# Splitting the first two adaLN modulation vectors (shift1, scale1) between VectorE and TensorE in the mixer prologue

A Trainium2 kernel in raw Bass, reviewed for correctness before it was run.

## The reference

~~~python
import jax, jax.numpy as jnp
from jax import lax
import numpy as np
D_MODEL = 1024
BATCH = 1
SEQ = 2048
DEPTH = 1
D_MIX = D_MODEL
D_CONV = D_MIX // 2
D_REC = D_MIX - D_CONV
CONV_WIDTH = 31
REC_EXPAND = 128
REC_HEADS = D_REC // REC_EXPAND
REC_DK = REC_EXPAND
REC_DV = D_REC // REC_HEADS
CHUNK = 64
D_IN = 2 * D_CONV + 4 * D_REC
IN_SPLITS = (D_CONV, 2 * D_CONV, 2 * D_CONV + D_REC, 2 * D_CONV + 2 * D_REC, 2 * D_CONV + 3 * D_REC)
N_GROUPS = 4
EXPERTS_PER_GROUP = 8
N_EXPERTS = N_GROUPS * EXPERTS_PER_GROUP
TOP_K = 2
D_EXPERT = D_MODEL // 4
EXPERT_BLOCK = 128
EPS = 1e-6
kernel_name = "hybrid_conv_hgrn2_hmoe_adaln"
def rms_norm(x, gain):
    xf = x.astype(jnp.float32)
    y = xf * lax.rsqrt(jnp.mean(xf * xf, axis=-1, keepdims=True) + EPS)
    return (y * gain.astype(jnp.float32)).astype(x.dtype)
def layer_norm(x, gain, bias):
    xf = x.astype(jnp.float32)
    mu = jnp.mean(xf, axis=-1, keepdims=True)
    xc = xf - mu
    y = xc * lax.rsqrt(jnp.mean(xc * xc, axis=-1, keepdims=True) + EPS)
    return (y * gain.astype(jnp.float32) + bias.astype(jnp.float32)).astype(x.dtype)
def conv_module(val, gate, dw_kernel, dw_bias, ln_gain, ln_bias):
    u = val * jax.nn.sigmoid(gate)
    u = lax.conv_general_dilated(
        u, dw_kernel[:, None, :].astype(u.dtype), window_strides=(1,),
        padding=[(CONV_WIDTH - 1, 0)],
        dimension_numbers=('NWC', 'WIO', 'NWC'),
        feature_group_count=D_CONV) + dw_bias.astype(u.dtype)
    u = layer_norm(u, ln_gain, ln_bias)
    return jax.nn.silu(u)
def hgrn2(q, f_logit, i, g, lb, norm_gain):
    B, S, _ = q.shape
    N = S // CHUNK
    out_dtype = q.dtype
    f32 = jnp.float32
    qf = jax.nn.silu(q.astype(f32))
    forget = lb + (1.0 - lb) * jax.nn.sigmoid(f_logit.astype(f32))
    k = 1.0 - forget
    log_f = jnp.log(forget)
    def heads(t, d):
        return t.reshape(B, N, CHUNK, REC_HEADS, d).transpose(0, 3, 1, 2, 4)
    qh, kh, lfh = heads(qf, REC_DK), heads(k, REC_DK), heads(log_f, REC_DK)
    vh = heads(i.astype(f32), REC_DV)
    b = jnp.cumsum(lfh, axis=3)
    b_last = b[:, :, :, -1:, :]
    q_dec = qh * jnp.exp(b)
    k_inv = kh * jnp.exp(-b)
    scores = jnp.einsum('bhncd,bhnsd->bhncs', q_dec, k_inv)
    causal = jnp.tril(jnp.ones((CHUNK, CHUNK), dtype=bool))
    scores = jnp.where(causal, scores, 0.0)
    o_intra = jnp.einsum('bhncs,bhnse->bhnce', scores, vh)
    k_end = kh * jnp.exp(b_last - b)
    chunk_state = jnp.einsum('bhncd,bhnce->nbhde', k_end, vh)
    chunk_decay = jnp.exp(b_last[:, :, :, 0, :]).transpose(2, 0, 1, 3)
    def step(state, inp):
        d_state, a = inp
        return state * a[..., None] + d_state, state
    s0 = jnp.zeros((B, REC_HEADS, REC_DK, REC_DV), f32)
    _, s_prev = lax.scan(step, s0, (chunk_state, chunk_decay))
    o_inter = jnp.einsum('bhncd,nbhde->bhnce', q_dec, s_prev)
    o = rms_norm(o_intra + o_inter, norm_gain)
    o = o.transpose(0, 2, 3, 1, 4).reshape(B, S, D_REC)
    return (o * jax.nn.silu(g.astype(f32))).astype(out_dtype)
def hier_moe(h, w_rg, b_rg, w_re, b_re, w_gate, w_up, w_down):
    B, S, D = h.shape
    T = B * S
    dt = h.dtype
    ht = h.reshape(T, D)
    f32 = jnp.float32
    group_p = jax.nn.softmax((ht @ w_rg).astype(f32) + b_rg.astype(f32), axis=-1)
    g_prob, g_idx = lax.top_k(group_p, 1)
    e_logit = ((ht @ w_re).astype(f32) + b_re.astype(f32)).reshape(T, N_GROUPS, EXPERTS_PER_GROUP)
    e_logit = jnp.take_along_axis(e_logit, g_idx[:, :, None], axis=1)[:, 0]
    e_p = jax.nn.softmax(e_logit, axis=-1)
    e_prob, e_local = lax.top_k(e_p, TOP_K)
    e_prob = e_prob / jnp.sum(e_prob, axis=-1, keepdims=True)
    weights = (g_prob * e_prob).reshape(-1)
    expert_ids = (g_idx * EXPERTS_PER_GROUP + e_local).reshape(-1)
    A = T * TOP_K
    token_ids = jnp.arange(A) // TOP_K
    order = jnp.argsort(expert_ids)
    sorted_e = expert_ids[order]
    sorted_tok = token_ids[order]
    counts = jnp.bincount(expert_ids, length=N_EXPERTS)
    padded = (counts + EXPERT_BLOCK - 1) // EXPERT_BLOCK * EXPERT_BLOCK
    pad_end = jnp.cumsum(padded)
    pad_start = pad_end - padded
    start = jnp.cumsum(counts) - counts
    dest = pad_start[sorted_e] + (jnp.arange(A) - start[sorted_e])
    n_rows = -(-A // EXPERT_BLOCK) * EXPERT_BLOCK + N_EXPERTS * EXPERT_BLOCK
    n_blocks = n_rows // EXPERT_BLOCK
    x_pad = jnp.zeros((n_rows, D), dt).at[dest].set(ht[sorted_tok])
    block_start = jnp.arange(n_blocks) * EXPERT_BLOCK
    block_expert = jnp.minimum(jnp.sum(block_start[:, None] >= pad_end[None, :], axis=1), N_EXPERTS - 1)
    def expert_block(args):
        xb, e = args
        hb = jax.nn.silu(xb @ w_gate[e]) * (xb @ w_up[e])
        return hb @ w_down[e]
    y_pad = lax.map(expert_block, (x_pad.reshape(n_blocks, EXPERT_BLOCK, D), block_expert))
    y_sorted = y_pad.reshape(n_rows, D)[dest] * weights[order][:, None].astype(dt)
    out = jnp.zeros((T, D), dt).at[sorted_tok].add(y_sorted)
    return out.reshape(B, S, D)
def setup_inputs(seed: int = 0) -> dict:
    key = jax.random.key(seed)
    ks = jax.random.split(key, 24)
    nrm = jax.random.normal
    f32 = jnp.float32
    L, D = DEPTH, D_MODEL
    return {
        "x": nrm(ks[0], (BATCH, SEQ, D), f32),
        "c": nrm(ks[1], (BATCH, D), f32),
        "w_ada": nrm(ks[2], (L, D, 6 * D), f32) * (0.5 * D ** -0.5),
        "b_ada": nrm(ks[3], (L, 6 * D), f32) * 0.01,
        "g_pre_mix": 1.0 + 0.01 * nrm(ks[4], (L, D), f32),
        "g_post_mix": 1.0 + 0.01 * nrm(ks[5], (L, D), f32),
        "w_in": nrm(ks[6], (L, D, D_IN), f32) * D ** -0.5,
        "dw_kernel": nrm(ks[7], (L, CONV_WIDTH, D_CONV), f32) * CONV_WIDTH ** -0.5,
        "dw_bias": nrm(ks[8], (L, D_CONV), f32) * 0.01,
        "conv_ln_gain": 1.0 + 0.01 * nrm(ks[9], (L, D_CONV), f32),
        "conv_ln_bias": nrm(ks[10], (L, D_CONV), f32) * 0.01,
        "lb_logits": nrm(ks[11], (L + 1, D_REC), f32) * 0.1,
        "rec_norm_gain": 1.0 + 0.01 * nrm(ks[12], (L, REC_DV), f32),
        "w_out": nrm(ks[13], (L, D_MIX, D), f32) * D_MIX ** -0.5,
        "g_pre_ffn": 1.0 + 0.01 * nrm(ks[14], (L, D), f32),
        "g_post_ffn": 1.0 + 0.01 * nrm(ks[15], (L, D), f32),
        "w_router_group": nrm(ks[16], (L, D, N_GROUPS), f32) * D ** -0.5,
        "b_router_group": nrm(ks[17], (L, N_GROUPS), f32) * 0.01,
        "w_router_expert": nrm(ks[18], (L, D, N_EXPERTS), f32) * D ** -0.5,
        "b_router_expert": nrm(ks[19], (L, N_EXPERTS), f32) * 0.01,
        "w_gate": nrm(ks[20], (L, N_EXPERTS, D, D_EXPERT), f32) * D ** -0.5,
        "w_up": nrm(ks[21], (L, N_EXPERTS, D, D_EXPERT), f32) * D ** -0.5,
        "w_down": nrm(ks[22], (L, N_EXPERTS, D_EXPERT, D), f32) * D_EXPERT ** -0.5,
    }
def reference(x, c, w_ada, b_ada, g_pre_mix, g_post_mix, w_in, dw_kernel, dw_bias,
              conv_ln_gain, conv_ln_bias, lb_logits, rec_norm_gain, w_out, g_pre_ffn,
              g_post_ffn, w_router_group, b_router_group, w_router_expert, b_router_expert,
              w_gate, w_up, w_down):
    cond = jax.nn.silu(c)
    lb_table = jnp.cumsum(jax.nn.softmax(lb_logits.astype(jnp.float32), axis=0), axis=0)
    for l in range(DEPTH):
        mod = (cond @ w_ada[l] + b_ada[l])[:, None, :]
        sh1, sc1, gt1, sh2, sc2, gt2 = jnp.split(mod, 6, axis=-1)
        h = rms_norm(x, g_pre_mix[l]) * (1.0 + sc1) + sh1
        proj = h @ w_in[l]
        cv, cg, q, f, i, g = jnp.split(proj, IN_SPLITS, axis=-1)
        y_conv = conv_module(cv, cg, dw_kernel[l], dw_bias[l], conv_ln_gain[l], conv_ln_bias[l])
        y_rec = hgrn2(q, f, i, g, lb_table[l], rec_norm_gain[l])
        y = jnp.concatenate([y_conv, y_rec], axis=-1) @ w_out[l]
        x = x + gt1 * rms_norm(y, g_post_mix[l])
        h = rms_norm(x, g_pre_ffn[l]) * (1.0 + sc2) + sh2
        y = hier_moe(h, w_router_group[l], b_router_group[l], w_router_expert[l],
                     b_router_expert[l], w_gate[l], w_up[l], w_down[l])
        x = x + gt2 * rms_norm(y, g_post_ffn[l])
    return x
_drawn_inputs = setup_inputs
def setup_inputs(seed=0):
    import zlib
    import numpy as np
    out = dict(_drawn_inputs(seed))
    spreads = {}
    factors = {'g_post_mix': 3.306,
     'dw_bias': 2.996,
     'conv_ln_gain': 3.862,
     'conv_ln_bias': 3.623,
     'lb_logits': 3.434,
     'rec_norm_gain': 3.389,
     'g_post_ffn': 8.0,
     'b_router_expert': 2.958}
    for name, (base, spread) in spreads.items():
        noise = np.random.default_rng([zlib.crc32(name.encode()), seed]).standard_normal(out[name].shape)
        drawn = base * np.exp(spread * noise) if base else spread * noise
        out[name] = __import__('jax').numpy.asarray(drawn.astype(out[name].dtype))
    for name, factor in factors.items():
        out[name] = (out[name] * factor).astype(out[name].dtype)
    return out
~~~

## The kernel before

This version passed the check below.

Parts that the change does not touch are left out, as marked.

~~~python
import concourse.bass as bass
from concourse import mybir
from contextlib import ExitStack
F32 = mybir.dt.float32
F32R = mybir.dt.float32r
I32 = mybir.dt.int32
U32 = mybir.dt.uint32
BF16 = mybir.dt.bfloat16
ALU = mybir.AluOpType
ACT = mybir.ActivationFunctionType
AX = mybir.AxisListType
P = 128
D = 1024
KD = D // P
SEQ = 2048
DC = 512
NCH = DC // P
NH = 4
CW = 31
HALO = CW - 1
T = 512
NB = SEQ // T
NT = T // P
CH = 64
NTILES = SEQ // P
NG, NEG = 4, 8
NE = NG * NEG
FE = 256
NR = NG + NE
EPS = 1e-6
NBLK = 64
MINBLK = 2 * SEQ // P
WSLOTS = 3
TAB = NBLK + 2
VEC = {}
# ... lines 36 to 41 left out
NVEC = _at
# ... lines 43 to 60 left out
def mixer_phase(nc, ap, c):
    with ExitStack() as ctx:
        sb = lambda n, s, d=F32: ctx.enter_context(nc.sbuf_tensor(n, s, d))
        def sem(n):
            c.mixer_sems.append(ctx.enter_context(nc.semaphore(n)))
            return c.mixer_sems[-1]
        col = lambda n, k: c.cols[:, VEC[n][0] + k:VEC[n][0] + k + 1]
        def overlaid(name, shape):
            with nc.sbuf_tensor(name, shape, F32) as values:
# ... lines 70 to 72 left out
        NSLOT = 3
# ... lines 74 to 100 left out
        bank = [ctx.enter_context(nc.psum_tensor(f"bank{i}", [P, 512], F32)) for i in range(4)]
        pS = ctx.enter_context(nc.psum_tensor("pS", [P, 512], F32))
        pO = ctx.enter_context(nc.psum_tensor("pO", [P, 512], F32))
        bank += [pS, pO]
        pD = ctx.enter_context(nc.psum_tensor("pD", [P, 512], F32))
        pT = ctx.enter_context(nc.psum_tensor("pT", [P, 512], F32))
# ... lines 107 to 142 left out
        CONV_STEPS, MASK_STEPS = NCH * CW + 2 * NCH, 11
# ... lines 144 to 146 left out
        NPIECE = 12
        GATE, Q, FG, VI, GG = DC, 2 * DC, 3 * DC, 4 * DC, 5 * DC
        PIECES = [((j * P, P), (GATE + j * P, P)) for j in range(NCH)]
        PIECES += [((Q + j * P, P), (FG + j * P, P)) for j in range(NH)]
        PIECES += [((VI + j * 256, 256),) for j in range(2)] + [((GG + j * 256, 256),) for j in range(2)]
        AU = 2 * NPIECE
        MODS, ADA_PIECES = 6, 12
# ... lines 154 to 156 left out
        ADA_TURN = {6: 1, 7: 1, 8: 2, 9: 2, 4: 3, 5: 3, 10: 1, 11: 2}
# ... lines 158 to 160 left out
        def load_ada(eng, p):
            m, half = p // 2, p % 2
            eng.dma_start(ada_slot[slot_of(p)], ap["w_ada"][0, half * 512:(half + 1) * 512, m * D:(m + 1) * D]
                          .rearrange("(k p) n -> p k n", p=P)).then_inc(ada_load(p)[0], 16)
        def load_vectors(eng):
            for name in VEC:
                a, b = VEC[name]
                eng.dma_start(tmp[a:b, 0:P], ap[name].rearrange("a (k p) -> (a k) p", p=P)).then_inc(vec_in, 16)
            eng.dma_start(scr[0:CW, 0:DC], ap["dw_kernel"][0]).then_inc(vec_in, 16)
        def win_bytes(t, j):
            per_block = sum(16 * len(PIECES[i]) for i in range(NPIECE) if i % NSLOT == j % NSLOT)
# ... lines 172 to 183 left out
        TILE_WORK = ("y", "r", "l", "ysum", "x1sum", "rin", "ynorm", "x1norm", "logit")
        NEXT_WORK = ("T", "piece", "xsum", "raw", "high", "split", "xnorm", "input", "rest")
        FIRST_WORK = ("ada", "columns", "rows", "bias", "mods", "gains", "row")
        LAST_WORK = ("late", "last", "group", "expert")
# ... lines 188 to 212 left out
        def _(sp):
# ... lines 214 to 218 left out
            def load_piece(t, j):
                wait(sp, proj_ready, t * AU + 2 * (j - NSLOT) + 2)
                if j == 2:
                    sp.wait_ge(xT_ready, (t + 1) * 2 * NT if t > 0 else 4)
                at = 0
                for a, n in PIECES[j]:
# ... lines 225 to 234 left out
                if t > 0:
                    for j in range(2):
                        load_piece(t, j)
                    for i in range(NT):
                        load_x(t, i)
                for j in range(2, NPIECE):
                    load_piece(t, j)
            sp.wait_ge(proj_ready, NB * AU)
            load_ada(sp, 10)
            for s in x1_stored:
                sp.wait_ge(s, 16 * EARLY_ROWS // 2)
            load_residual(sp, ap, c, range(EARLY_ROWS // 2))
            sp.wait_ge(ada_summed, 8)
            load_ada(sp, 11)
        @block.gpsimd
        def _(pool):
            def load_residual(t, w):
                pool.dma_start(xres[:, w % 2], x_d[tile_no(t, w) * P:tile_no(t, w) * P + P, :]).then_inc(res_in[w % 2], 16)
            def clear_y(g):
                pool.dma_start(ap["y"][g * P:(g + 1) * P, :].rearrange("p (a n) -> p a n", n=64),
                               c.zeros[:].unsqueeze(1).to_broadcast([P, D // 64, 64])).then_inc(y_cleared, 16)
            def store(t, ws):
                if t < NB:
                    pool.wait_ge(proj_ready, (t + 1) * AU)
                else:
# ... lines 260 to 294 left out
            ch.step(nc.gpsimd.iota(c.first8[:], [[1, NEG]], base=0, channel_multiplier=0, allow_small_or_imprecise_dtypes=True))
            ch.sync()
            assert ch.n == MASK_STEPS
            pool.dma_start(c.wroute[:, :, 0:NG], ap["w_router_group"][0].rearrange("(k p) n -> p k n", p=P),
                           allow_slow_non_contiguous=True).then_inc(route_in, 16)
            pool.dma_start(c.wroute[:, :, NG:NR],
                           ap["w_router_expert"][0].rearrange("(k p) n -> p k n", p=P)).then_inc(route_in, 16)
            pool.dma_start(c.brow[0:1, 0:NG], ap["b_router_group"]).then_inc(route_in, 16)
            pool.dma_start(c.brow[0:1, NG:NR], ap["b_router_expert"]).then_inc(route_in, 16)
            pool.wait_ge(win_in[1], win_bytes(0, 1))
            pool.wait_ge(ada_summed, 1)
            load_ada(pool, 6)
            pool.wait_ge(ada_summed, 2)
            load_ada(pool, 7)
            pool.wait_ge(ada_summed, 5)
            load_ada(pool, 8)
            for n, p in enumerate((9, 4, 5)):
                pool.wait_ge(ada_used, n + 1)
                load_ada(pool, p)
            pool.wait_ge(ada_summed, 7)
            pool.dma_start(wo[:], ap["w_out"][0].rearrange("(k p) n -> p k n", p=P)).then_inc(wo_in, 16)
            for t in range(NB + 1):
                store(t, [w for w in range(NT) if present("y", (w,), t)])
            for s in x1_stored + xn_stored:
                pool.wait_ge(s, NB * 32)
            pool.wait_ge(y_cleared, (NTILES + 1) * 16)
        @block.tensor
        def _(pe):
            taken = {4: (cols_ready, 1), 5: (cols_ready, 1)}
            def take(kind, i, half, t):
                n = bank_of((kind, i, half), t)
                if n in taken:
                    pe.wait_ge(*taken[n])
                taken[n] = reader((kind, i, half), t)
                return bank[n]
            def turn_in(t, i):
                pe.wait_ge(x_normed, t * NT + i + 1)
                for half in range(2):
# ... lines 333 to 335 left out
                        last = nc.tensor.transpose(out[:, j * P:(j + 1) * P], xt_of(t, i)[:, k * P:(k + 1) * P], c.ident[:])
                    last.then_inc(xT_ready, 1)
            def ada_row(outs, p, first, final):
                for r in range(2):
                    for k in range(4):
                        last = nc.tensor.matmul(outs[r][0:1, :], cond[:, 4 * (p % 2) + k:4 * (p % 2) + k + 1],
                                                ada_slot[slot_of(p)][:, k, r * 512:(r + 1) * 512], start=first and k == 0,
                                                stop=final and k == 3, skip_group_check=True)
                last.then_inc(ada_used, 1)
            def row_to_column(out, j, first):
                return nc.tensor.matmul(out[:, j:j + 1], c.grow[0:1, j * P:(j + 1) * P], c.ones[0:1, 0:1], start=first, stop=True,
                                        skip_group_check=True)
            def late_row():
                pe.wait_ge(*ada_load(7))
                ada_row((pS, pO), 7, True, True)
            def ada_columns(m):
                pe.wait_ge(ada_summed, {0: 2, 1: 4, 3: 5, 2: 7, 5: 9}[m])
                if m == 3:
                    pe.wait_ge(*row_saved(2))
                if m == 2:
                    pe.wait_ge(*row_saved(4))
                    for j in range(KD):
                        last = row_to_column(bank[1], j, True)
                    last.then_inc(ada_cols_done, 1)
                if m == 5:
                    pe.wait_ge(masked, NB * NT)
                out = {2: bank[0][:, 0:KD], 5: pS[:, 0:KD]}.get(m, pT[:, m * KD:(m + 1) * KD])
                for j in range(KD):
                    last = nc.tensor.matmul(out[:, j:j + 1], ada_acc[m][:, j * P:(j + 1) * P],
                                            c.ones[:, 0:1], start=True, stop=m != 3, skip_group_check=True)
                    if m == 3:
                        last = row_to_column(out, j, False)
                last.then_inc(ada_cols_done, 1)
            def ada_half(half):
                p = 8 + half
                if half == 0:
                    for n in range(2):
                        pe.wait_ge(*taken[n])
                pe.wait_ge(*ada_load(p))
                ada_row(bank[0:2], p, half == 0, half == 1)
            def piece_half(t, n):
# ... lines 377 to 488 left out
            def turn_outputs(t, i):
# ... lines 490 to 492 left out
                else:
                    pe.wait_ge(state_ready, t * 2 * NT + (5 if i == 1 else 2 * NT))
                out = (pT, pD)[i % 2]
                for h in range(NH):
                    last = nc.tensor.transpose(out[:, h * P:(h + 1) * P], ob[:, i % 2, h * P:(h + 1) * P], c.ident[:])
                last.then_inc(oT_psum, 1)
            def gain_rows():
                for r in range(2):
                    pe.wait_ge(diag_ready, r + 1)
                    nc.tensor.matmul(bank[r][:], c.ones[:], diag[r], start=True, stop=True).then_inc(row_done, 1)
                for n in (2, 3):
                    pe.wait_ge(*taken[n])
                pe.wait_ge(route_in, 64)
                for k in range(KD):
# ... lines 507 to 509 left out
            def bias_rows():
                pe.wait_ge(bias_ready, 1)
                nc.tensor.matmul(bank[3][:, 0:NR], c.ones[0:1, :], c.brow[0:1, :], start=True, stop=True).then_inc(row_done, 1)
                for n in range(4):
                    taken[n] = mod_ready, 2
            ORDER = [("ada", 0), ("y", 0, 0), ("T", 0), ("mean",), ("T", 1), ("y", 0, 1), ("T", 2), ("var",), ("T", 3),
# ... lines 516 to 529 left out
                        {"ada": ada_half, "columns": lambda: ada_columns(2), "rows": gain_rows, "bias": bias_rows}[kind](*at)
                    elif kind in LAST_WORK:
                        ada_columns(5)
                    else:
                        {"y": y_half, "r": router_turn, "l": logits, "mean": mean, "var": variance, "A": scores, "B": state_sums,
                         "O": outputs, "oT": turn_outputs}[kind](t, *at)
            pe.wait_ge(mask_step, MASK_STEPS)
            pe.wait_ge(vec_in, 16 * (len(VEC) + 1))
            nc.tensor.transpose(pS[:, 0:NVEC], tmp[0:NVEC, 0:P], c.ident[0:NVEC, 0:NVEC])
            for k in range(NCH):
                last = nc.tensor.transpose(pO[:, k * CW:(k + 1) * CW], scr[0:CW, k * P:(k + 1) * P], c.ident[0:CW, 0:CW])
            last.then_inc(turned, 1)
            for i in range(3):
                turn_in(0, i)
            ada_columns(0)
            ada_columns(1)
            turn_in(0, 3)
            for t in range(NB):
                project(t)
                steps(t)
            steps(NB)
        @block.scalar
        def _(act):
            A = nc.scalar.activation
            logs = lambda: act.preload_act_table_set("natural_log_exp_and_others")
            def x_sums(t, i):
                ch = Chain(act, a_norm, t * 2 * NT + 2 * i)
                if i == 0:
# ... lines 558 to 569 left out
            def high_input(t, i):
                tok = slice(i * P, (i + 1) * P)
                for half in range(2):
                    act.wait_ge(hT_raw[half], t * NT + i + 1)
                A(hT_high[:, :, tok], hT[:, :, tok], ACT.Copy).then_inc(hT_split, 1)
            def split_piece(t, j):
                act.wait_ge(win_in[j % NSLOT], win_bytes(t, j))
# ... lines 577 to 583 left out
                else:
                    wait(act, proj_ready, t * AU + 2 * (j - NSLOT) + 2)
                A(win_high[:, j % NSLOT], win[:, j % NSLOT], ACT.Copy).then_inc(high_ready, 1)
            def gates(t):
                for j in range(NCH):
                    act.wait_ge(proj_ready, t * AU + 2 * j + 2)
                    if j == 0:
                        wait(act, ln_normed, t * NCH)
                    A(u[:, j, HALO:], bank[(2 * j + 1) % 4][:], ACT.Sigmoid).then_inc(gate_sig, 1)
                    split_piece(t, j + 2)
                for h in range(NH):
                    n = 8 + 2 * h
                    act.wait_ge(proj_ready, t * AU + n + 1)
                    if h == 0:
                        wait(act, o_ready, t * NT)
                        wait(act, keT_psum, t * NT)
                    A(ke[:, h], bank[n % 4][:], ACT.Sigmoid).then_inc(q_parts, 1)
                    A(qd[:, h], bank[n % 4][:], ACT.Copy).then_inc(q_parts, 1)
                    act.wait_ge(proj_ready, t * AU + n + 2)
                    A(ki[:, h], bank[(n + 1) % 4][:], ACT.Sigmoid).then_inc(q_parts, 1)
                    split_piece(t, NCH + h + 2)
                for h in range(NH):
                    n = t * NH + h
                    act.wait_ge(q_parts, 3 * n + 3)
                    A(ki[:, h], ki[:, h], ACT.Identity, scale=c.oneless[:, h:h + 1], bias=c.lb[:, h:h + 1]).then_inc(forget_ready, 1)
                    act.wait_ge(forget_ready, n + 1)
                    act.wait_ge(q_gated, n + 1)
                    A(ke[:, h], ki[:, h], ACT.Identity, scale=-1.0, bias=c.ones[:, 0:1]).then_inc(ke_ready, 1)
                for j in range(2):
                    for half in range(2):
                        n = 16 + 2 * j + half
                        act.wait_ge(proj_ready, t * AU + n + 1)
                        src = bank[n % 4][:].rearrange("p (a b) -> p a b", a=2)
                        A(v[:, 2 * half:2 * half + 2, j * 256:(j + 1) * 256], src, ACT.Copy).then_inc(v_ready, 1)
                        if t == 0 and n == 18:
                            save_row((pS, pO), 1)
                    split_piece(t, 10 + j)
                for j in range(2):
                    for half in range(2):
                        n = 20 + 2 * j + half
                        act.wait_ge(proj_ready, t * AU + n + 1)
                        if n == 20:
                            wait(act, o_gated, t * NT)
                        src = bank[n % 4][:].rearrange("p (a b) -> p a b", a=2)
                        A(gs[:, 2 * half:2 * half + 2, j * 256:(j + 1) * 256], src, ACT.Silu).then_inc(g_parts, 1)
                logs()
            def save_row(rows, uses):
                act.wait_ge(ada_used, uses)
                if uses > 1:
                    act.wait_ge(ada_cols_done, 3)
                for r in range(2):
                    A(c.grow[0:1, r * 512:(r + 1) * 512], rows[r][0:1, :], ACT.Copy).then_inc(cond_ready, 1)
            def log_forget(t, h):
                act.wait_ge(ke_ready, t * NH + h + 1)
                A(ki[:, h], ki[:, h], ACT.Ln).then_inc(logf_ready, 1)
            def head_exps(t, h):
                n = t * NH + h
                act.wait_ge(b_ready, n + 1)
                if h > 0:
                    act.wait_ge(exp_used, 3 * n - 1)
                A(scr[:, 0:T], ki[:, h], ACT.Exp).then_inc(exp_ready, 1)
                A(decay[:, h], ki[:, h, CH - 1::CH], ACT.Exp).then_inc(exp_ready, 1)
                A(scr[:, T:2 * T], ki[:, h], ACT.Exp, scale=-1.0).then_inc(exp_ready, 1)
            def end_exp(t, h):
                act.wait_ge(diff_ready, t * NH + h + 1)
# ... lines 649 to 677 left out
            def router_in(t, w):
                g = tile_no(t, w)
                act.wait_ge(x1_stored[w % 2], t * 32 + 16 * (w // 2))
                for half in range(2):
                    act.wait_ge(rT_ready, 2 * g + half + 1)
                    A(yt[:, w % 2, half * 512:(half + 1) * 512], place("r", w, half, t)[:], ACT.Copy).then_inc(rin_ready, 1)
            def squares(t, k):
                act.wait_ge(centred, t * NCH + k + 1)
                A(sq[:, k, :], cv[:, k], ACT.Square).then_inc(squared, 1)
            def variance(t):
                act.wait_ge(var_ready, t + 1)
                A(sq[:, 0, :], pO[:], ACT.Ln, bias=c.epsc[:], scale=1.0 / DC).then_inc(a_ln, 1)
                act.wait_ge(a_ln, 5 * t + 1)
                A(sq[:, 0, :], sq[:, 0, :], ACT.Exp, scale=-0.5).then_inc(ln_rstd, 1)
# ... lines 692 to 696 left out
            def save_keys(t, i):
                act.wait_ge(keT_psum, t * NT + i + 1)
                if i >= 2:
                    act.wait_ge(dstate_ready, t * 2 * NT + 2 * (i - 1))
                A(scr[:, (i % 2) * 512:(i % 2 + 1) * 512], pT[:], ACT.Copy).then_inc(keT_ready, 1)
            def square_outputs(t, i):
                act.wait_ge(o_saved, t * NT + i + 1)
# ... lines 704 to 716 left out
            ORDER = [("ln", 0), ("xsum", 0), ("xsum", 1), ("ln", 1), ("ln", 2), ("raw", 0), ("end", 0), ("exps", 0), ("xsum", 2),
                     ("raw", 1), ("sq", 0), ("sq", 1), ("sq", 2), ("xsum", 3), ("sq", 3), ("raw", 2), ("exps", 1),
                     ("end", 1), ("raw", 3), ("ln", 3), ("exps", 2), ("end", 2), ("var",), ("ysum", 0), ("exps", 3),
                     ("end", 3), ("gate",), ("row",), ("key", 0), ("x1sum", 0), ("ysum", 1), ("key", 1), ("rin", 0), ("osq", 0),
                     ("high", 0), ("orstd", 0), ("x1sum", 1), ("key", 2), ("turned", 0), ("rin", 1), ("osq", 1),
                     ("high", 1), ("orstd", 1), ("high", 2), ("split", 0), ("turned", 1), ("ysum", 2), ("x1sum", 2),
                     ("high", 3), ("osq", 2), ("key", 3), ("orstd", 2), ("ysum", 3), ("rin", 2), ("x1sum", 3),
                     ("osq", 3), ("orstd", 3), ("rin", 3), ("split", 1), ("turned", 2), ("turned", 3)]
            def steps(t):
                for kind, *at in ORDER:
                    if not present(kind, at, t):
                        continue
                    if kind in NEXT_WORK:
                        {"xsum": x_sums, "raw": raw_input, "high": high_input, "split": split_piece}[kind](t + 1, *at)
                    elif kind in FIRST_WORK:
                        save_row(bank[0:2], 3)
                    else:
                        {"ln": log_forget, "exps": head_exps, "end": end_exp, "sq": squares, "var": variance, "gate": conv_gate,
                         "ysum": y_sums, "x1sum": x1_sums, "rin": router_in, "key": save_keys, "osq": square_outputs,
                         "orstd": outputs_rstd, "turned": save_turned}[kind](t, *at)
            load_vectors(act)
            act.wait_ge(cols_ready, 1)
            A(cond, cond, ACT.Silu).then_inc(cond_ready, 1)
            logs()
            act.wait_ge(lb_in, 1)
            A(lbt[:, 1:3], lbt[:, 1:3], ACT.Exp).then_inc(cond_ready, 1)
            for i in range(NT):
                x_sums(0, i)
            split_piece(0, 0)
            act.wait_ge(scale1_ready, 1)
            for i in range(NT):
                raw_input(0, i)
                high_input(0, i)
            split_piece(0, 1)
            for t in range(NB):
                gates(t)
                steps(t)
            steps(NB)
        @block.vector
        def _(dve):
            V = nc.vector
            def norm_in(t, i):
                dve.wait_ge(x_rstd, t * NT + i + 1)
                V.tensor_scalar(xt_of(t, i), xt_of(t, i), sums[:, i:i + 1], None, ALU.mult).then_inc(x_normed, 1)
            def ada_sums(m, halves=(0, 1)):
                if m in (2, 5):
                    dve.wait_ge(proj_ready, AU if m == 2 else NB * AU)
                for half in halves:
                    p = 2 * m + half
                    dve.wait_ge(*ada_load(p))
                    for k in range(4):
                        w, factor = ada_slot[slot_of(p)][:, k], cond[:, 4 * half + k:4 * half + k + 1]
# ... lines 769 to 785 left out
            def rest_of_input(t, i):
                dve.wait_ge(hT_split, t * NT + i + 1)
                tok = slice(i * P, (i + 1) * P)
                V.tensor_tensor(hT_rest[:, :, tok], hT[:, :, tok], hT_high[:, :, tok].bitcast(F32),
                                ALU.subtract).then_inc(hT_ready, 1)
            def rest_of_piece(t, j):
                dve.wait_ge(high_ready, t * NPIECE + j + 1)
                V.tensor_tensor(win_rest[:, j % NSLOT], win[:, j % NSLOT], win_high[:, j % NSLOT].bitcast(F32), ALU.subtract).then_inc(rest_ready, 1)
            def conv(t):
                ch = Chain(dve, conv_step, t * CONV_STEPS)
                done = {}
                def gated(j):
                    dve.wait_ge(gate_sig, t * NCH + j + 1)
                    V.tensor_tensor(u[:, j, HALO:], bank[(2 * j) % 4][:], u[:, j, HALO:], ALU.mult).then_inc(u_ready, 1)
                def taps(pair, w0, w1):
                    for w in range(w0, w1):
# ... lines 802 to 867 left out
            def decayed(t, h):
                n = t * NH + h
                dve.wait_ge(exp_ready, 3 * n + 2)
                dve.wait_ge(q_gated, n + 1)
                V.tensor_tensor(qd[:, h], qd[:, h], scr[:, 0:T], ALU.mult).then_inc(exp_used, 1)
                dve.wait_ge(exp_ready, 3 * n + 3)
                dve.wait_ge(diff_ready, n + 1)
                V.tensor_tensor(ki[:, h], ke[:, h], scr[:, T:2 * T], ALU.mult).then_inc(exp_used, 1)
                dve.wait_ge(end_ready, n + 1)
                dve.wait_ge(exp_used, 3 * n + 2)
# ... lines 878 to 912 left out
            def mask(t, i):
                dve.wait_ge(score_ready, t * NT + i + 1)
                V.copy_predicated(c.scoreT[:, i % 2].rearrange("p (h n) -> p h n", h=NH),
                                  c.causal[:].bitcast(I32).unsqueeze(1).to_broadcast([P, NH, P]),
                                  pS[:].rearrange("p (h n) -> p h n", h=NH)).then_inc(masked, 1)
            def next_state(t, i, s):
                m = 2 * i + s
# ... lines 920 to 928 left out
            def save_outputs(t, i):
# ... lines 930 to 934 left out
                else:
                    dve.wait_ge(oT_psum, t * NT)
                V.tensor_copy(ob[:, i % 2], pO[:]).then_inc(o_saved, 1)
            def output_squares(t, i):
                dve.wait_ge(o_squared, t * NT + i + 1)
# ... lines 940 to 948 left out
            ORDER = [("group",), ("xnorm", 0), ("scan", 0), ("xnorm", 1), ("diff", 0), ("raw", 0), ("late", 0), ("centre",), ("xnorm", 2),
# ... lines 950 to 976 left out
            def modulation():
                dve.wait_ge(ada_cols_done, 5)
                for m, columns in ((4, bank[1]), (2, bank[0])):
                    mod_chain.step(V.tensor_tensor(m_of(m), columns[:, 0:KD], b_ada_of(m), ALU.add))
# ... lines 981 to 990 left out
            def gains():
# ... lines 992 to 994 left out
                dve.wait_ge(row_done, 3)
                V.tensor_tensor(c.brow[0:1, :], c.brow[0:1, :], bank[2][0:1, 0:NR], ALU.add).then_inc(bias_ready, 1)
                for k in range(KD):
                    mod_chain.step(V.tensor_scalar(c.wroute[:, k, :], c.wroute[:, k, :], c.scale2[:, k:k + 1], None, ALU.mult))
# ... lines 999 to 1007 left out
            def last_gain():
                dve.wait_ge(ada_cols_done, MODS)
                mod_chain.link(V.tensor_tensor(c.gcol[:, KD:2 * KD], pS[:, 0:KD], b_ada_of(5), ALU.add))
                mod_chain.link(V.tensor_tensor(c.gcol[:, KD:2 * KD], c.gcol[:, KD:2 * KD], cols("g_post_ffn"), ALU.mult))
            ch = mod_chain = Chain(dve, mod_step)
            ch.step(V.memset(c.state[:], 0.0))
            ch.step(V.memset(c.scoreT[:], 0.0))
            dve.wait_ge(turned, 1)
            ch.step(V.tensor_copy(c.taps[:], pO[:, 0:NCH * CW]))
            ch.step(V.tensor_copy(c.cols[:], pS[:, 0:NVEC]))
# ... lines 1018 to 1020 left out
            l0, l1 = c.cols[:, lb0:lb0 + NCH], c.cols[:, lb0 + NCH:lb0 + 2 * NCH]
            ch.link(V.tensor_tensor(lbt[:, 0], l0, l1, ALU.max))
            ch.step(V.tensor_tensor(lbt[:, 1], l0, lbt[:, 0], ALU.subtract))
            ch.link(V.tensor_tensor(lbt[:, 2], l1, lbt[:, 0], ALU.subtract))
            dve.sem_inc(lb_in, 1)
            dve.wait_ge(cond_ready, 2)
            ch.link(V.tensor_tensor(lbt[:, 3], lbt[:, 1], lbt[:, 2], ALU.add))
            ch.link(V.reciprocal(lbt[:, 0], lbt[:, 3]))
            ch.link(V.tensor_tensor(c.lb[:], lbt[:, 1], lbt[:, 0], ALU.mult))
            ch.step(V.tensor_scalar(c.oneless[:], c.lb[:], -1.0, 1.0, ALU.mult, ALU.add))
            norm_in(0, 0)
            norm_in(0, 1)
            ada_sums(0)
            norm_in(0, 2)
            norm_in(0, 3)
            ada_sums(1)
            dve.wait_ge(ada_cols_done, 2)
            mod_chain.link(V.tensor_tensor(mod[:, 0:2 * KD], pT[:, 0:2 * KD], c.cols[:, VEC["b_ada"][0]:VEC["b_ada"][0] + 2 * KD], ALU.add))
            mod_chain.step(V.scalar_tensor_tensor(out=c.scale1[:], in0=m_of(1), scalar=1.0, in1=cols("g_pre_mix"),
                                                  op0=ALU.add, op1=ALU.mult))
            mod_chain.link(V.tensor_copy(c.shift1[:], m_of(0)))
            dve.sem_inc(scale1_ready, 1)
            for i in range(NT):
                modulate(0, i)
            rest_of_piece(0, 0)
            for i in range(NT):
                rest_of_input(0, i)
            rest_of_piece(0, 1)
            for t in range(NB):
                conv(t)
                if t == 0:
                    dve.wait_ge(ada_cols_done, 3)
                    mod_chain.link(V.tensor_tensor(m_of(3), pT[:, 3 * KD:4 * KD], b_ada_of(3), ALU.add))
                    dve.sem_inc(mod_ready, 1)
                steps(t)
            steps(NB)
def choose_group(nc, c, link, rows):
# ... lines 1058 to 1083 left out
EARLY_ROWS = 8
EARLY, LATE = slice(0, NTILES - 2), slice(NTILES - 2, NTILES)
def routing_stage(nc, ap, c):
    with ExitStack() as ctx:
        sb = lambda n, s, d=F32: ctx.enter_context(nc.sbuf_tensor(n, s, d))
        sem = c.sem
        psum = lambda n: ctx.enter_context(nc.psum_tensor(n, [P, 512], F32))
        NA = 2 * NTILES
        GROUP, NEAR = 8, 20
# ... lines 1093 to 1147 left out
    def route_scalar(act):
        A = nc.scalar.activation
# ... lines 1150 to 1155 left out
        A(behind[:], behindf[:], ACT.Copy)
        A(one16[:], c.ones[:], ACT.Copy).then_inc(route_act_step, 1)
        act.wait_ge(expert_in, 1)
        A(expert_odds[:], c.e8[1][:], ACT.Exp)
# ... lines 1160 to 1163 left out
        def place(q):
            part = slice(GROUP * q, GROUP * q + GROUP)
            act.wait_ge(equal_ready, q + 1)
            A(at_blk[:, part, 0], at_blk[:, part, 0], ACT.Copy, scale=here[:]).then_inc(table_ready, 1)
        def distances(first, last):
            for n in range(first, last):
# ... lines 1170 to 1176 left out
        act.wait_ge(route_act_step, 3)
        A(at_row[:, NEAR:NA], at_row[:, NEAR:NA], ACT.Relu, scale=-1.0, bias=c.ones[:, 0:1]).then_inc(table_ready, 1)
        place(2)
        place(3)
        act.preload_act_table_set("silu_and_others")
        act.wait_ge(weight_psum, 1)
        A(c.weight_turned[:], pw[0:NA, 0:P], ACT.Copy).then_inc(weight_saved, 1)
        act.wait_ge(weight_saved, 1)
        act.dma_start(ap["weight"].rearrange("(t p) a -> t (p a)", p=P), c.weight_turned[:]).then_inc(c.weight_stored, 16)
    def route_tensor(pe):
        flat = lambda a: a.rearrange("p e t -> p (e t)")
        pe.wait_ge(diag_ready, 1)
        for r in range(2):
            nc.tensor.matmul(pg[r][:], c.ones[:], diag[:, 4 * r:4 * r + 4].rearrange("p a b -> p (a b)"),
                             start=True, stop=True).then_inc(gain_psum, 1)
        pe.wait_ge(route_act_step, 1)
        pe.wait_ge(hot_ready, 1)
        nc.tensor.matmul(pc[:, 0:NE], one16[:], cum[:, :, NTILES - 1], start=True, stop=True).then_inc(rank_ready, 1)
        nc.tensor.matmul(pr[:], behind[:], flat(hot[:]), start=True, stop=False)
        nc.tensor.matmul(pr[:], one16[:], flat(cum[:]), start=False, stop=True).then_inc(rank_ready, 1)
        for first, past, tables, rows in ((0, 8, 1, 2), (8, 16, 2, 3), (NEAR, 24, 4, 3), (16, NEAR, 4, 4), (24, NA, 5, 4)):
            pe.wait_ge(table_ready, tables)
# ... lines 1199 to 1203 left out
        pe.wait_ge(spread_ready, 1)
        nc.tensor.matmul(pk[:, 0:2 * NE + TAB], c.ones[:], spread[:], start=True, stop=True).then_inc(ranks_ready, 1)
        pe.wait_ge(weight_ready, 1)
        nc.tensor.transpose(pw[0:NA, 0:P], weight[:].rearrange("p k t -> p (k t)"), c.ident[:]).then_inc(weight_psum, 1)
    def route_vector(dve):
        V = nc.vector
        L = Chain(dve, dve_step).link
# ... lines 1211 to 1313 left out
def fetch_rows(nc, pool, ap, c, b, s, n):
    nc.gpsimd.tensor_copy(c.rows[:, s:s + 1], c.block_token[:, bass.ds(b, 1)]).then_inc(c.row_copied, 1)
    wait_apart(pool, c.row_copied, n, c.pool_passed)
    pool.indirect_dma_start(c.xg[:, s], None, ap["xn"], bass.IndirectOffsetOnAxis(c.rows[:, s:s + 1], 0),
                            bounds_check=SEQ - 1, oob_is_err=False).then_inc(c.xg_in[s], 16)
def load_gate_up(eng, ap, c, e, s):
    w = lambda name: ap[name][0][bass.ds(e, 1)].rearrange("a (k p) n -> p (a k) n", p=P)
# ... lines 1321 to 1324 left out
def expert_stage(nc, ap, c):
# ... lines 1326 to 1328 left out
    QK = 2
    NQ = KD // QK
    xg = c.xg
    x_high = sb("x_high", [P, KD, P], F32R)
    with nc.sbuf_tensor("x_raw", [P, KD, P], F32) as x_raw:
        pass
    x_rest = sb("x_rest", [P, KD, P], F32R)
    with nc.sbuf_tensor("scaled", [P, 3 * D + 3 * P], F32) as c.scaled:
# ... lines 1337 to 1361 left out
    def expert_sync(sp):
# ... lines 1363 to 1393 left out
        ROUNDS = NTILES // 2
# ... lines 1395 to 1406 left out
    def expert_gpsimd(pool):
        fetch = lambda b, s, n: fetch_rows(nc, pool, ap, c, b, s, n)
        def fetch_weight(b, s):
            nc.gpsimd.tensor_copy(assigned[:, s:s + 1], c.block_assign[:, bass.ds(b, 1)]).then_inc(assigned_copied, 1)
            wait_apart(pool, assigned_copied, b + 1, pool_passed)
            pool.indirect_dma_start(c.row_weight[:, s:s + 1], None, ap["weight"], bass.IndirectOffsetOnAxis(assigned[:, s:s + 1], 0),
                                    bounds_check=2 * SEQ - 1, oob_is_err=False).then_inc(weight_in[s], 16)
        def store(b, s, before):
            nc.gpsimd.tensor_copy(places[:, s:s + 1], c.block_place[:, bass.ds(b, 1)]).then_inc(place_copied, 1)
# ... lines 1416 to 1509 left out
    def expert_scalar(act):
        A = nc.scalar.activation
        def round_weights(b, slot, q):
            if not (isinstance(b, int) and b == 0):
                act.wait_ge(quarter_done, 4 * b - 3 + q)
            A(w_high[:, QK * q:QK * q + QK, :], c.wgu[:, bass.ds(slot, 1), QK * q:QK * q + QK, :].rearrange("p a k n -> p (a k) n"),
              ACT.Copy).then_inc(w_high_ready, 1)
        def empty_turned(b):
            act.wait_ge(x_turned, 2 * b + 1)
# ... lines 1519 to 1523 left out
        def round_input(b, half):
            act.wait_ge((x_raw_act, x_raw_dve)[half], b + 1)
            A(x_high[:, 4 * half:4 * half + 4, :], x_raw[:, 4 * half:4 * half + 4, :], ACT.Copy).then_inc(x_high_ready, 1)
        def gate(b, s):
            act.wait_ge(quarter_done, 4 * b + 4)
# ... lines 1529 to 1578 left out
    def expert_vector(dve):
        V = nc.vector
# ... lines 1581 to 1641 left out
def combine_stage(nc, ap, c, out):
    sem = c.sem
    ON_PE = (0, 1, 4, 7, 10)
    GROUPS = [(0,), (1,)] + [(i, i + 1) for i in range(2, NTILES, 2)]
# ... lines 1646 to 1659 left out
    STORE_ORDER = [2, 3, 0, 5, 1, 6, 8, 4, 9, 11, 12, 7, 13, 14, 10, 15]
    SAVE_AFTER = {0: 5, 1: 7, 4: 9, 7: 11, 10: 15}
# ... lines 1662 to 1677 left out
    def combine_scalar(act):
        A = nc.scalar.activation
# ... lines 1680 to 1727 left out
    def combine_vector(dve):
        V = nc.vector
# ... lines 1730 to 1748 left out
INPUTS = ["x", "c", "w_ada", "b_ada", "g_pre_mix", "g_post_mix", "w_in", "dw_kernel", "dw_bias",
# ... lines 1750 to 1753 left out
def build(nc, ap, out):
    c = Kept()
    c.mixer_sems = []
    with ExitStack() as ctx:
        sb = lambda n, s, d=F32: ctx.enter_context(nc.sbuf_tensor(n, s, d))
# ... lines 1759 to 1765 left out
        c.pool_passed, c.sp_passed = (ctx.enter_context(nc.semaphore(n)) for n in ("pool_passed", "sp_passed"))
        ap["x1"] = nc.dram_tensor("x1_dram", (SEQ, D), F32, kind=DEBUG_KIND).ap()
        ap["xn"] = nc.dram_tensor("xn_dram", (SEQ, D), F32, kind=DEBUG_KIND).ap()
        ap["y"] = nc.dram_tensor("y_dram", (SEQ + P, D), F32, kind="Internal").ap()
        ap["weight"] = nc.dram_tensor("weight_dram", (2 * SEQ, 1), F32, kind="Internal").ap()
        with ExitStack() as chosen:
            kb = lambda n, s, d=F32: chosen.enter_context(nc.sbuf_tensor(n, s, d))
# ... lines 1773 to 1779 left out
        with ExitStack() as projected:
            c.hT_high = projected.enter_context(nc.sbuf_tensor("hT_high", [P, KD, T], F32R))
            with nc.sbuf_tensor("hT", [P, KD, T], F32) as c.hT:
                pass
            c.hT_rest = projected.enter_context(nc.sbuf_tensor("hT_operand", [P, KD, T], F32R))
        c.x1_early = sb("x1_early", [P, EARLY_ROWS, D])
        c.x1_in = ctx.enter_context(nc.semaphore("x1_in"))
        with ExitStack() as mix:
            mb = lambda n, s, d=F32: mix.enter_context(nc.sbuf_tensor(n, s, d))
# ... lines 1789 to 1799 left out
        c.sem = lambda n: ctx.enter_context(nc.semaphore(n))
        c.routed = c.sem("routed")
        with ExitStack() as moe:
            eb = lambda n, s, d=F32: moe.enter_context(nc.sbuf_tensor(n, s, d))
# ... lines 1804 to 1817 left out
            c.kept_psum = lambda n: moe.enter_context(nc.psum_tensor(n, [P, 512], F32))
# ... lines 1819 to 1845 left out
DEBUG_KIND = "Internal"
def kernel(**inputs):
# ... lines 1848 to 1852 left out
    for name in INPUTS:
        a = np.ascontiguousarray(inputs[name])
        arrays[f"{name}_in"] = a
        ap[name] = nc.dram_tensor(f"{name}_in", a.shape, mybir.dt.from_np(a.dtype), kind="ExternalInput").ap()
    out = nc.dram_tensor("out", (1, SEQ, D), F32, kind="ExternalOutput").ap()
# ... lines 1858 to 1861 left out
~~~

## The change

The prologue of the mixer waits on shift1 and scale1, for which VectorE used to sum all four halves of `w_ada`. The change gives halves 1 and 3 to TensorE as row matmuls (`early_row`) and adds VectorE's partial sums into the same PSUM rows with a ones matmul (`whole_row`). ScalarE saves the rows to SBUF, and TensorE turns them into columns of `pT`. The counts on `ada_summed`, `ada_used`, `cond_ready` and `turned` are renumbered, and x transposes are interleaved to keep TensorE busy.

~~~diff
--- before.py
+++ after.py
@@ -243,9 +243,9 @@
             load_ada(sp, 10)
             for s in x1_stored:
                 sp.wait_ge(s, 16 * EARLY_ROWS // 2)
             load_residual(sp, ap, c, range(EARLY_ROWS // 2))
-            sp.wait_ge(ada_summed, 8)
+            sp.wait_ge(ada_summed, 6)
             load_ada(sp, 11)
         @block.gpsimd
         def _(pool):
             def load_residual(t, w):
@@ -303,16 +303,16 @@
             pool.dma_start(c.brow[0:1, NG:NR], ap["b_router_expert"]).then_inc(route_in, 16)
             pool.wait_ge(win_in[1], win_bytes(0, 1))
             pool.wait_ge(ada_summed, 1)
             load_ada(pool, 6)
-            pool.wait_ge(ada_summed, 2)
+            pool.wait_ge(ada_used, 1)
             load_ada(pool, 7)
-            pool.wait_ge(ada_summed, 5)
+            pool.wait_ge(ada_summed, 3)
             load_ada(pool, 8)
             for n, p in enumerate((9, 4, 5)):
-                pool.wait_ge(ada_used, n + 1)
+                pool.wait_ge(ada_used, n + 3)
                 load_ada(pool, p)
-            pool.wait_ge(ada_summed, 7)
+            pool.wait_ge(ada_summed, 5)
             pool.dma_start(wo[:], ap["w_out"][0].rearrange("(k p) n -> p k n", p=P)).then_inc(wo_in, 16)
             for t in range(NB + 1):
                 store(t, [w for w in range(NT) if present("y", (w,), t)])
             for s in x1_stored + xn_stored:
@@ -344,17 +344,34 @@
                 last.then_inc(ada_used, 1)
             def row_to_column(out, j, first):
                 return nc.tensor.matmul(out[:, j:j + 1], c.grow[0:1, j * P:(j + 1) * P], c.ones[0:1, 0:1], start=first, stop=True,
                                         skip_group_check=True)
+            def early_row(p):
+                pe.wait_ge(cond_ready, 1)
+                pe.wait_ge(cols_ready, 1)
+                pe.wait_ge(*ada_load(p))
+                ada_row(bank[p + 1:p + 3], p, True, False)
+                taken[p + 1] = taken[p + 2] = row_saved(p + 1)
+            def whole_row(m):
+                pe.wait_ge(ada_summed, m + 1)
+                for r in range(2):
+                    nc.tensor.matmul(bank[2 * m + 2 + r][0:1, :], c.ones[:, 0:1], ada_acc[m][:, r * 512:(r + 1) * 512],
+                                     start=False, stop=True, skip_group_check=True).then_inc(turned, 1)
+            def early_columns(m):
+                for r in range(2):
+                    pe.wait_ge(*row_saved(2 * m + 1 + r))
+                    for j in range(4 * r, 4 * r + 4):
+                        last = nc.tensor.transpose(pT[:, m * KD + j:m * KD + j + 1], (c.grow, scr)[m][0:1, j * P:(j + 1) * P], c.ident[0:1, 0:1])
+                last.then_inc(ada_cols_done, 1)
             def late_row():
                 pe.wait_ge(*ada_load(7))
                 ada_row((pS, pO), 7, True, True)
             def ada_columns(m):
-                pe.wait_ge(ada_summed, {0: 2, 1: 4, 3: 5, 2: 7, 5: 9}[m])
+                pe.wait_ge(ada_summed, {3: 3, 2: 5, 5: 7}[m])
                 if m == 3:
-                    pe.wait_ge(*row_saved(2))
+                    pe.wait_ge(*row_saved(6))
                 if m == 2:
-                    pe.wait_ge(*row_saved(4))
+                    pe.wait_ge(*row_saved(8))
                     for j in range(KD):
                         last = row_to_column(bank[1], j, True)
                     last.then_inc(ada_cols_done, 1)
                 if m == 5:
@@ -538,12 +555,17 @@
             nc.tensor.transpose(pS[:, 0:NVEC], tmp[0:NVEC, 0:P], c.ident[0:NVEC, 0:NVEC])
             for k in range(NCH):
                 last = nc.tensor.transpose(pO[:, k * CW:(k + 1) * CW], scr[0:CW, k * P:(k + 1) * P], c.ident[0:CW, 0:CW])
             last.then_inc(turned, 1)
-            for i in range(3):
-                turn_in(0, i)
-            ada_columns(0)
-            ada_columns(1)
+            early_row(1)
+            turn_in(0, 0)
+            turn_in(0, 1)
+            whole_row(0)
+            early_row(3)
+            whole_row(1)
+            early_columns(0)
+            early_columns(1)
+            turn_in(0, 2)
             turn_in(0, 3)
             for t in range(NB):
                 project(t)
                 steps(t)
@@ -615,9 +637,9 @@
                         act.wait_ge(proj_ready, t * AU + n + 1)
                         src = bank[n % 4][:].rearrange("p (a b) -> p a b", a=2)
                         A(v[:, 2 * half:2 * half + 2, j * 256:(j + 1) * 256], src, ACT.Copy).then_inc(v_ready, 1)
                         if t == 0 and n == 18:
-                            save_row((pS, pO), 1)
+                            save_row((pS, pO), 3)
                     split_piece(t, 10 + j)
                 for j in range(2):
                     for half in range(2):
                         n = 20 + 2 * j + half
@@ -628,12 +650,15 @@
                         A(gs[:, 2 * half:2 * half + 2, j * 256:(j + 1) * 256], src, ACT.Silu).then_inc(g_parts, 1)
                 logs()
             def save_row(rows, uses):
                 act.wait_ge(ada_used, uses)
-                if uses > 1:
-                    act.wait_ge(ada_cols_done, 3)
+                act.wait_ge(ada_cols_done, 2 if uses == 3 else 3)
                 for r in range(2):
                     A(c.grow[0:1, r * 512:(r + 1) * 512], rows[r][0:1, :], ACT.Copy).then_inc(cond_ready, 1)
+            def save_early_row(m):
+                for r in range(2):
+                    act.wait_ge(turned, 2 * m + r + 2)
+                    A((c.grow, scr)[m][0:1, r * 512:(r + 1) * 512], bank[2 * m + 2 + r][0:1, :], ACT.Copy).then_inc(cond_ready, 1)
             def log_forget(t, h):
                 act.wait_ge(ke_ready, t * NH + h + 1)
                 A(ki[:, h], ki[:, h], ACT.Ln).then_inc(logf_ready, 1)
             def head_exps(t, h):
@@ -728,9 +753,9 @@
                         continue
                     if kind in NEXT_WORK:
                         {"xsum": x_sums, "raw": raw_input, "high": high_input, "split": split_piece}[kind](t + 1, *at)
                     elif kind in FIRST_WORK:
-                        save_row(bank[0:2], 3)
+                        save_row(bank[0:2], 5)
                     else:
                         {"ln": log_forget, "exps": head_exps, "end": end_exp, "sq": squares, "var": variance, "gate": conv_gate,
                          "ysum": y_sums, "x1sum": x1_sums, "rin": router_in, "key": save_keys, "osq": square_outputs,
                          "orstd": outputs_rstd, "turned": save_turned}[kind](t, *at)
@@ -741,9 +766,11 @@
             act.wait_ge(lb_in, 1)
             A(lbt[:, 1:3], lbt[:, 1:3], ACT.Exp).then_inc(cond_ready, 1)
             for i in range(NT):
                 x_sums(0, i)
+            save_early_row(0)
             split_piece(0, 0)
+            save_early_row(1)
             act.wait_ge(scale1_ready, 1)
             for i in range(NT):
                 raw_input(0, i)
                 high_input(0, i)
@@ -1029,21 +1056,21 @@
             ch.link(V.tensor_tensor(c.lb[:], lbt[:, 1], lbt[:, 0], ALU.mult))
             ch.step(V.tensor_scalar(c.oneless[:], c.lb[:], -1.0, 1.0, ALU.mult, ALU.add))
             norm_in(0, 0)
             norm_in(0, 1)
-            ada_sums(0)
+            ada_sums(0, (0,))
             norm_in(0, 2)
             norm_in(0, 3)
-            ada_sums(1)
+            ada_sums(1, (0,))
+            rest_of_piece(0, 0)
             dve.wait_ge(ada_cols_done, 2)
             mod_chain.link(V.tensor_tensor(mod[:, 0:2 * KD], pT[:, 0:2 * KD], c.cols[:, VEC["b_ada"][0]:VEC["b_ada"][0] + 2 * KD], ALU.add))
             mod_chain.step(V.scalar_tensor_tensor(out=c.scale1[:], in0=m_of(1), scalar=1.0, in1=cols("g_pre_mix"),
                                                   op0=ALU.add, op1=ALU.mult))
             mod_chain.link(V.tensor_copy(c.shift1[:], m_of(0)))
             dve.sem_inc(scale1_ready, 1)
             for i in range(NT):
                 modulate(0, i)
-            rest_of_piece(0, 0)
             for i in range(NT):
                 rest_of_input(0, i)
             rest_of_piece(0, 1)
             for t in range(NB):
~~~

## The check

The check is the build for the chip, then a run in the instruction-level simulator with its race detector on. The run must end, and the outputs must be finite and agree with the reference within bounds. The ways it can end:

A. it passes
B. a data race: two accesses to the same memory (SBUF, PSUM or DRAM) that nothing orders, a PSUM bank conflict among them
C. a semaphore race: a wait that different increments can meet, or an increment or clear that is not ordered with a wait and can change what the wait sees
D. deadlock or hang: instructions wait on each other for ever, whether the build finds the cycle, the simulator stops, or the run times out
E. NaN or inf turns up in an output or on the way
F. wrong values: finite, but they differ from the reference by more than the check allows
G. a read of memory that was never written or still holds another tile's data, or an access out of bounds
H. the build refuses the kernel: no space, an operand or instruction that the hardware rules do not allow, or a check of the builder such as low-precision accumulation
I. the chip stops the program with an error

## The review, before the run

**Semaphore renumbering**
- `ada_summed` now counts p = 0, 2, 6, 4, 5, 10, 11 as 1 to 7. The new waits agree: 1 for load 6, 3 for load 8, 5 for `wo`, 6 for load 11, and `{3: 3, 2: 5, 5: 7}` in `ada_columns`.
- `ada_used` counts p = 1, 3, 7, 8, 9 as 1 to 5. Load 7 waits 1, loads 9, 4 and 5 wait 3, 4 and 5, and `save_row` waits 3 and 5. These agree.
- `cond_ready` goes Silu 1, Exp 2, early rows 3 to 6, p = 7 row 7 and 8, last row 9 and 10. The old uses of `row_saved(2)` and `row_saved(4)` imply `row_saved(n)` is `cond_ready >= n + 2`. So `row_saved(6)` and `row_saved(8)` are right.
- `turned` is 1 after the vector transposes, then 2 to 5 from `whole_row`. `2 * m + r + 2` matches.

**Buffers found safe**
- `c.grow`: the p = 7 save waits `ada_cols_done` 2, which follows the transposes that read the early row.
- `scr`: ScalarE writes its row only after `turned` reaches 4, later than the transpose of `dw_kernel`.
- `pS` and `pO`: `early_row` waits `cols_ready`, so the vector copies have left those banks.
- Row arithmetic: `cond` columns 4 to 7 serve odd p. `start=True` only at k = 0 followed by `start=False` in `whole_row` continues one sum.
- `rest_of_piece(0, 0)` moved ahead of the `ada_cols_done` wait. It needs `high_ready` 1, which follows `save_early_row(0)`. That is no cycle by itself.

**PSUM banks: the least trusted place**

The new TensorE order is `early_row(1)`, `turn_in(0, 0)`, `turn_in(0, 1)`, `whole_row(0)`, `early_row(3)`, `whole_row(1)`, then the columns.

A turned x tile is 8 blocks of 128 fp32 columns, so it fills two banks. Its readers are `raw_input(0, i)` on ScalarE and `modulate(0, i)` on VectorE. Both come after `scale1_ready`, which now needs `ada_cols_done` 2 from `early_columns(1)`. No x tile can leave PSUM before the rows are finished.

`bank_of` is not shown, but the old order constrains it. Three tiles were turned before `ada_columns(0)` could run, and `take` waits for the earlier reader of a bank. Those tiles therefore needed six different banks, and `bank` visibly holds six. Only 4 and 5 start in `taken`, with `cols_ready`, so the likely map is tile 0 in 0 and 1, tile 1 in 2 and 3, tile 2 in 4 and 5.

`early_row(1)` now writes `bank[2:4]` and sets `taken[p + 1] = taken[p + 2] = row_saved(p + 1)`, so `taken[2]` and `taken[3]` become `cond_ready >= 4`. Then:
- `turn_in(0, 1)` calls `take`, gets bank 2, and TensorE waits for `cond_ready` 4.
- ScalarE has raised it to 2. `save_early_row(0)` waits `turned` 2.
- `turned` 2 comes from `whole_row(0)`, which stands after `turn_in(0, 1)` in TensorE's in-order program.

That closes a cycle between TensorE and ScalarE. VectorE then stops too, in `rest_of_piece(0, 0)`, because `split_piece(0, 0)` sits behind ScalarE's wait.

Another map does not rescue the order. Two tiles need four banks that survive until scale1, while the rows claim 2, 3, 4 and 5 and the columns claim `pT`. The Trainium skill's PSUM page gives eight banks per partition, so only 0, 1 and `pD` remain. If tile 1 lay in 4 and 5 instead, `early_row(3)` would overwrite partition 0 of unread x data without waiting for its reader. That would give wrong values rather than a hang.

A safe order needs `whole_row(0)` ahead of any `turn_in` that takes banks 2 or 3. It also needs `early_row(3)` to use banks holding no unread tile.

Chances: A 4%, B 3%, C 1%, D 84%, E 1%, F 5%, G 1%, H 1%, I 0%.

Forecast: D

## The result

The version deadlocked.

~~~text
DeadlockException: Deadlock detected!
simulate(): machine quiescent with 38 timeline(s) still parked — deadlock:
  core 0 I-257: parked on SemWait { wait: SyncWait { sync_type: semaphore, id: 119, ant_name: Some("ada_summed"), wait_mode: sem_ge_imm, wait_value: Some(3), wait_reg: None }, receive_overhead_ns: 8 }
  core 0 I-418: parked on DeviceAcquire { device: Engine { engine: PE, component: WAIT_STAGE }, role: OTHER, parts: DeviceParts { mask: 65535, mode: 0 } }
  core 0 I-418: parked on SemWait { wait: SyncWait { sync_type: semaphore, id: 107, ant_name: Some("cond_ready"), wait_mode: sem_ge_imm, wait_value: Some(4), wait_reg: None }, receive_overhead_ns: 29 }
  core 0 I-419: parked on DeviceAcquire { device: Engine { engine: PE, component: WAIT_STAGE }, role: OTHER, parts: DeviceParts { mask: 65535, mode: 0 } }
  core 0 I-420: parked on DeviceAcquire { device: Engine { engine: PE, component: WAIT_STAGE }, role: OTHER, parts: DeviceParts { mask: 65535, mode: 0 } }
  core 0 I-421: parked on DeviceAcquire { device: Engine { engine: PE, component: WAIT_STAGE }, role: OTHER, parts: DeviceParts { mask: 65535, mode: 0 } }
  core 0 I-423: parked on DeviceAcquire { device: Engine { engine: PE, component: WAIT_STAGE }, role: OTHER, parts: DeviceParts { mask: 65535, mode: 0 } }
  core 0 I-424: parked on DeviceAcquire { device: Engine { engine: PE, component: WAIT_STAGE }, role: OTHER, parts: DeviceParts { mask: 65535, mode: 0 } }
  core 0 I-425: parked on DeviceAcquire { device: Engine { engine: PE, component: WAIT_STAGE }, role: OTHER, parts: DeviceParts { mask: 65535, mode: 0 } }
  core 0 I-426: parked on DeviceAcquire { device: Engine { engine: PE, component: WAIT_STAGE }, role: OTHER, parts: DeviceParts { mask: 65535, mode: 0 } }
  core 0 I-5408: parked on SemWait { wait: SyncWait { sync_type: semaphore, id: 105, ant_name: Some("turned"), wait_mode: sem_ge_imm, wait_value: Some(2), wait_reg: None }, receive_overhead_ns: 8 }
  core 0 I-5410: parked on DeviceAcquire { device: Engine { engine: Activation, component: WAIT_STAGE }, role: OTHER, parts: DeviceParts { mask: 65535, mode: 0 } }
  core 0 I-5412: parked on DeviceAcquire { device: Engine { engine: Activation, component: WAIT_STAGE }, role: OTHER, parts: DeviceParts { mask: 65535, mode: 0 } }
  core 0 I-5414: parked on DeviceAcquire { device: Engine { engine: Activation, component: WAIT_STAGE }, role: OTHER, parts: DeviceParts { mask: 65535, mode: 0 } }
  core 0 I-5416: parked on DeviceAcquire { device: Engine { engine: Activation, component
~~~

## The repair

A later version passed the same check. Against the failing version:

~~~diff
--- before.py
+++ after.py
@@ -552,23 +552,23 @@
                          "O": outputs, "oT": turn_outputs}[kind](t, *at)
             pe.wait_ge(mask_step, MASK_STEPS)
             pe.wait_ge(vec_in, 16 * (len(VEC) + 1))
             nc.tensor.transpose(pS[:, 0:NVEC], tmp[0:NVEC, 0:P], c.ident[0:NVEC, 0:NVEC])
             for k in range(NCH):
                 last = nc.tensor.transpose(pO[:, k * CW:(k + 1) * CW], scr[0:CW, k * P:(k + 1) * P], c.ident[0:CW, 0:CW])
             last.then_inc(turned, 1)
             early_row(1)
             turn_in(0, 0)
-            turn_in(0, 1)
             whole_row(0)
             early_row(3)
             whole_row(1)
             early_columns(0)
+            turn_in(0, 1)
             early_columns(1)
             turn_in(0, 2)
             turn_in(0, 3)
             for t in range(NB):
                 project(t)
                 steps(t)
             steps(NB)
         @block.scalar
         def _(act):
~~~

## Which parts matter

Each of these was run through the same check:

- only the part of the repair at lines 561 to 561 (from `turn_in(0, 1)`) of the failing version: read memory that it had not written, or went out of bounds ("RuntimeError: Attempt to read data for psum tensor bank3 (id: 4) accessed memory that's partially uninitialized")
- only the part of the repair at lines 566 to 566 (from `early_columns(1)`) of the failing version: deadlocked, as before

## Why

The cause is the place of `turn_in(0, 1)` in TensorE's program, between `early_row(1)` and `whole_row(0)`.

TensorE's order is `early_row(1)`, `turn_in(0, 0)`, `turn_in(0, 1)`, `whole_row(0)`. `early_row(1)` writes `bank[2:4]` and sets `taken[p + 1] = taken[p + 2] = row_saved(p + 1)`. With p = 1, banks 2 and 3 may be taken again only after `row_saved(2)`, which is `cond_ready` 4.

ScalarE's order is the Silu (`cond_ready` 1), the Exp (2), the `x_sums`, then `save_early_row(0)`. For r = 0 it waits `turned` 2 and its copy raises `cond_ready` to 3. For r = 1 it waits `turned` 3 and raises `cond_ready` to 4. `turned` is 1 after the vector transposes, and the next two increments come from `whole_row(0)`.

The waiter, `turn_in(0, 1)`, stands before the holder, `whole_row(0)`, in one in-order program. TensorE waits for `cond_ready` 4, ScalarE waits for `turned` 2, and `turned` 2 lies behind TensorE's own wait.

The tool reports both ends. I-418 is parked on `cond_ready` 4 with PE instructions queued behind it, and I-5408 is parked on `turned` 2. `early_columns(0)` also contains a wait for `row_saved(2)`, but it follows `whole_row(0)`, so `turned` would already have reached 2.

I-257 is parked on `ada_summed` 3, which matches Pool's wait before `load_ada(pool, 8)`. It is a consequence: the third sum comes after the two that VectorE does in this prologue, and VectorE's `rest_of_piece(0, 0)` needs `high_ready` from a `split_piece` behind ScalarE's wait.

The repair has two edits.
- Removing `turn_in(0, 1)` from its early place breaks the cycle. Run alone, it did not deadlock. It failed on a read of `bank3` that was "partially uninitialized", since tile 1 was then never turned while its readers stayed. This also shows that bank 3 was read while part of it was unwritten, which fits tile 1 living there with only the row from `early_row(1)` and `whole_row(0)` written so far.
- Putting `turn_in(0, 1)` after `early_columns(0)` restores the tile. Run alone, with the early call still present, it deadlocked as before.

Both edits are therefore needed, and together they cure the fault. `early_columns(0)` itself waits for `row_saved(1)` and `row_saved(2)`, so `cond_ready` is 4 before banks 2 and 3 are taken. Tile 0 stays ahead of `whole_row(0)`, and the version passes, so tile 0 does not use the row's banks. Placing the call directly after `whole_row(0)` should break this cycle too (not run).

The renumbered waits on `ada_summed`, `ada_used` and `cond_ready` are unchanged by the repair and passed with it.

The evidence does not show `bank_of`. It does not settle why `bank3` is named rather than bank 2, nor exactly where VectorE was parked, since the list is cut off.

## On a chip

Yes, it would hang there too, because the cycle consists of ordinary semaphore waits in two in-order engine programs and not of a checker rule. The Trainium skill's page "Debugging Trainium Hangs" lists an unsatisfiable set of semaphore waits among the causes of a hang, and its "TensorE: Matmul & The Clock Gate" page says that matmuls stay in program order and only weight loads are pulled ahead; no run on a chip is shown.

## The review in hindsight

The review was right and named the cycle that the tool reported. The deciding step was to rebuild the hidden bank map from the old order: three tiles turned before `ada_columns(0)` need six banks, so tile 1 most likely sits in 2 and 3. From there it counted `row_saved(2)` as `cond_ready` 4 and placed `whole_row(0)` after `turn_in(0, 1)`. The parked waits on `cond_ready` 4 and `turned` 2 match those numbers.

The map was an inference, and the review said so. It gave the alternative, tile 1 in banks 4 and 5, a different outcome. The part run that names `bank3` speaks against that alternative.

Its proposed safe order, "`whole_row(0)` ahead of any `turn_in` that takes banks 2 or 3", is what the repair does. Its statement that VectorE stops in `rest_of_piece(0, 0)` is consistent with Pool's parked wait but is not visible in the truncated list. No real flaw stands out.

## What to carry to other kernels

When a change borrows a buffer for a short-lived result, list every later take of that buffer and put the instruction that lets the result be drained ahead of the first such take in the same engine's program. A guard such as `taken[n]` holds back later calls of `take` on that bank (not writes such as `early_row`'s, which bypass `take`), but it becomes a deadlock if the guarded event depends on work issued later by the waiting engine. Correct semaphore counts do not rule this out, so walk each engine's order as well. When moving a call to break a cycle, keep the call: deleting it left its readers with unwritten memory.
